# A change to a kernel

A Trainium2 kernel in raw Bass. Each change is traced through the code before it is run; then its result is given, and at the end why.

## The inputs

From the reference program:

~~~python
D_MODEL = 1024
BATCH = 1
SEQ = 1024
DEPTH = 1
DEC_BATCH = 8
DEC_SEQ = 4
PAST_LEN = 4096
PAGE_SIZE = 128
EPS = 1e-6
N_MEM = 256
SSD_HEADS = 8
SSD_HEAD_DIM = 64
SSD_WIDTH = SSD_HEADS * SSD_HEAD_DIM
SSD_GROUPS = 2
SSD_STATE = 128
SSD_CONV = 4
SSD_CHUNK = 128
SSD_CONV_DIM = SSD_WIDTH + 2 * SSD_GROUPS * SSD_STATE
ATT_HEADS = 8
ATT_KV_HEADS = 2
ATT_GROUP = ATT_HEADS // ATT_KV_HEADS
ATT_HEAD_DIM = 64
ATT_WIDTH = ATT_HEADS * ATT_HEAD_DIM
ATT_KV_WIDTH = ATT_KV_HEADS * ATT_HEAD_DIM
WINDOW = 128
ATT_SCALE = ATT_HEAD_DIM ** -0.5
MIX_WIDTH = SSD_WIDTH + ATT_WIDTH
X_HEADS = 4
X_HEAD_DIM = D_MODEL // X_HEADS
X_SCALE = X_HEAD_DIM ** -0.5
D_FF = -(-8 * D_MODEL // (3 * 256)) * 256
IN_SPLITS = (SSD_WIDTH, SSD_CONV_DIM, SSD_HEADS, ATT_WIDTH, ATT_KV_WIDTH, ATT_KV_WIDTH)
IN_DIM = sum(IN_SPLITS)
SPLIT_AT = tuple(int(s) for s in np.cumsum(IN_SPLITS)[:-1])
kernel_name = 'hymba_ssd_swa_sink_memxattn_step'
~~~

The reference program's inputs, by name, type and shape:

~~~text
x_prompt: float32 [1, 1024, 1024]
x_sample: float32 [8, 4, 1024]
state_ssm: float32 [1, 8, 8, 64, 128]
state_conv: float32 [1, 8, 3, 1024]
cache_win_k: float32 [1, 8, 128, 2, 64]
cache_win_v: float32 [1, 8, 128, 2, 64]
cache_mem_k: float32 [1, 8, 256, 4, 256]
cache_mem_v: float32 [1, 8, 256, 4, 256]
mem_prompt: float32 [1, 256, 1024]
g_mix_pre: float32 [1, 1024]
w_in: float32 [1, 1024, 2312]
conv_w: float32 [1, 4, 1024]
conv_b: float32 [1, 1024]
dt_bias: float32 [1, 8]
a_log: float32 [1, 8]
d_skip: float32 [1, 8]
g_ssd_norm: float32 [1, 512]
sinks: float32 [1, 8]
w_out: float32 [1, 1024, 1024]
g_mix_post: float32 [1, 1024]
g_x_pre: float32 [1, 1024]
w_xq: float32 [1, 1024, 1024]
g_mem: float32 [1, 1024]
w_xk: float32 [1, 1024, 1024]
w_xv: float32 [1, 1024, 1024]
w_xo: float32 [1, 1024, 1024]
g_x_post: float32 [1, 1024]
g_ffn_pre: float32 [1, 1024]
w_gate: float32 [1, 1024, 2816]
w_up: float32 [1, 1024, 2816]
w_down: float32 [1, 2816, 1024]
g_ffn_post: float32 [1, 1024]
~~~

## The kernel

This version passes the check below. Parts that the changes do not touch are left out, as marked.

~~~python
from contextlib import ExitStack
import concourse.bass as bass
from concourse import mybir
F32 = mybir.dt.float32
F32R = mybir.dt.float32r
ALU = mybir.AluOpType
ACT = mybir.ActivationFunctionType
ds = bass.ds
P = 128
D = 1024
KT = D // P
SEQ = 1024
# ... lines 13 to 25 left out
EPS = 1e-6
# ... lines 27 to 38 left out
def group_rows(t):
    return NS if t == NCH else P
# ... lines 41 to 155 left out
        at = window(c, 3, halves(3), ())
        for k in range(KT):
            do["memory"](MEM0 + 8 * (c - 6) + k, place(at, k))
def build_mixers(nc, spent, io, mixT, residual, ident, h_hi, h_lo, panels):
    ctx = ExitStack()
    with ctx:
        def sb(name, shape, dt=F32):
            return ctx.enter_context(nc.sbuf_tensor(name, shape, dt))
# ... lines 164 to 199 left out
        mhalf = sb("c_mhalf", [P, 9])
# ... lines 201 to 243 left out
        bank = [ctx.enter_context(nc.psum_tensor(f"bank{n}", [P, 512], F32)) for n in range(8)]
# ... lines 245 to 254 left out
        S = {n: sem(n) for n in names}
# ... lines 256 to 360 left out
        def _(pool):
# ... lines 362 to 430 left out
            def usq(c):
                pool.wait_ge(S["usq_done"], ready(2 * c + 1))
                pool.tensor_tensor(rsu[:], ssu[:], eps[:, 0:2], ALU.add).then_inc(S["um_done"], 1)
                pool.wait_ge(S["um_done"], ready(c))
                pool.tensor_tensor(rsu[:], rsu[:], mhalf[:, 0:2], ALU.pow).then_inc(S["ur_done"], 1)
# ... lines 436 to 449 left out
        def _(act):
# ... lines 451 to 486 left out
            def cv0(c, j0):
                g, i = place(c)
                acc = conv_place(where_of(c))[0]
                for j in range(j0, j0 + 4):
# ... lines 491 to 493 left out
                    act.activation(acc[:, j, :], proj[:, g % 2, j, P * i:P * i + P], ACT.Identity,
                                   bias=convb[:, j:j + 1], scale=convw[:, 0, j:j + 1]).then_inc(S["conv0_done"], 1)
# ... lines 496 to 499 left out
            def gates(c):
                g, i = place(c)
                act.wait_ge(S["zs_done"], ready(c - 1))
                act.activation(tz[:], proj[:, g % 2, T_Z:T_Z + 4, 3 + P * i:3 + P * i + P], ACT.Tanh, scale=0.5).then_inc(S["tanhz_done"], 1)
            def kq(c):
# ... lines 505 to 507 left out
                act.activation(qs[:], proj[:, g % 2, T_Q:T_Q + 4, cols], ACT.Copy, scale=0.125).then_inc(S["qs_done"], 1)
# ... lines 509 to 534 left out
            def usq(c):
                act.wait_ge(S["u_done"], ready(c))
                for q in range(2):
                    act.activation(un[:, 256 * q:256 * q + 256], yt[:, 256 * q:256 * q + 256], ACT.Square,
                                   scale=1.0 / 16, accum_out=ssu[:, q:q + 1]).then_inc(S["usq_done"], 1)
# ... lines 540 to 580 left out
            def start():
# ... lines 582 to 591 left out
                act.activation(convw[:].rearrange("p t k -> p (t k)"), bank[7][:, 0:32], ACT.Copy, scale=0.5).then_inc(S["cols_done"], 1)
                act.activation(convb[:], bank[7][:, 32:40], ACT.Copy, scale=0.5).then_inc(S["cols_done"], 1)
                act.activation(gssd[:], bank[7][:, 40:44], ACT.Copy).then_inc(S["cols_done"], 1)
                act.activation(dna[:, 0:8], nega[:], ACT.Exp).then_inc(S["cols_done"], 1)
                act.activation(dna[:, 8:16], nsink[:], ACT.Copy, scale=-1.0).then_inc(S["cols_done"], 1)
                act.wait_ge(S["cols_done"], ready(4))
                act.activation(nega[:], dna[:, 0:8], ACT.Copy, scale=-1.0).then_inc(S["cols_done"], 1)
# ... lines 599 to 606 left out
        def _(dve):
# ... lines 608 to 629 left out
            def dt_part(d, step):
# ... lines 631 to 635 left out
                if step == 0:
                    dve.wait_ge(S["dtT_done"], ready(2 * d + 1))
                    dve.wait_ge(S["adt_done"], ready(d - 1))
                    dve.tensor_tensor(v3(dx), v3(bank[4][:, 384:408]), bc(dtb[0:rows, :].rearrange("p (o n) -> p o n", o=1), [rows, chunks, 8]),
                                      ALU.add).then_inc(S["dt_steps"], 1)
                    dve.wait_ge(S["dt_steps"], ready(6 * d))
                    dve.scalar_tensor_tensor(v(dna), v(dx), -1.0, v(dx), ALU.mult, ALU.min).then_inc(S["dt_steps"], 1)
                elif step == 1:
                    dve.wait_ge(S["dt_exp"], ready(2 * d))
                    dve.tensor_scalar(v(du), v(de), 1.0, None, ALU.add).then_inc(S["dt_steps"], 1)
                    dve.wait_ge(S["dt_steps"], ready(6 * d + 2))
                    dve.tensor_scalar(v(dv), v(du), -1.0, 1e-30, ALU.add, ALU.max).then_inc(S["dt_steps"], 1)
# ... lines 648 to 651 left out
                else:
# ... lines 653 to 657 left out
                    dve.tensor_tensor(v(dl), v(dl), v(dv), ALU.add).then_inc(S["dt_steps2"], 1)
# ... lines 659 to 667 left out
            def tap(c, t):
# ... lines 669 to 676 left out
                dve.tensor_tensor(acc, acc, tc_, ALU.add).then_inc(S["conv_done"], 1)
# ... lines 678 to 686 left out
            def xc_(c):
# ... lines 688 to 690 left out
                dve.scalar_tensor_tensor(xc[:], tc_, 1.0, acc, ALU.add, ALU.mult).then_inc(S["xc_done"], 1)
# ... lines 692 to 714 left out
            def sc_(c, r):
# ... lines 716 to 719 left out
                for h in range(4):
                    q = 4 * r + h
                    dve.tensor_tensor_reduce(sc[:, h, :], bank[5 + h % 2][:, 256 * (h // 2):256 * (h // 2) + 256], mask[:],
                                             1.0, -3.0e38, ALU.add, ALU.max, mx[:, q:q + 1]).then_inc(S["msk_done"], 1)
# ... lines 724 to 739 left out
            def yd_(c):
# ... lines 741 to 743 left out
                dve.tensor_tensor(yt[:], bank[7][:], yd[:], ALU.add).then_inc(S["t_ydiag"], 1)
            def yo(c):
# ... lines 746 to 752 left out
                dve.tensor_tensor(yt[:], yt[:], un[:], ALU.add).then_inc(S["t_y"], 1)
# ... lines 754 to 756 left out
            def cs(c):
                dve.wait_ge(S["chst_done"], ready(c))
                dve.wait_ge(S["sdec_done"], ready(c))
                dve.tensor_tensor(st[:], bank[2][:], st[:], ALU.add).then_inc(S["state_done"], 1)
# ... lines 761 to 980 left out
def mix_samples(nc, spent, io, mixT, ident, B):
    R = NS
    proj, bank, w = B["proj"], B["bank"], B
# ... lines 984 to 1028 left out
    S, raw_full = w["S"], w["raw_full"]
# ... lines 1030 to 1050 left out
    at = {e: {n: k + 1 for k, n in enumerate(names)} for e, names in order.items()}
# ... lines 1052 to 1056 left out
    def after(e, name):
        return sems[e], at[e][name]
# ... lines 1059 to 1062 left out
    ctm_done, btm_done, stT_pe, stT_done, yoff_done, ch_done, sdec_done, snew_done = (
        sem(n) for n in "s_ctm s_btm s_stTpe s_stT s_yoff s_ch s_sdec s_snew".split())
# ... lines 1065 to 1109 left out
    def _(pool):
# ... lines 1111 to 1150 left out
        pool.tensor_tensor(rsu, ssu, w["eps"][0:R, 0:2], ALU.add).then_inc(*step("pool", "um"))
        pool.wait_ge(*after("pool", "um"))
        pool.tensor_tensor(rsu, rsu, w["mhalf"][0:R, 0:2], ALU.pow).then_inc(*step("pool", "ur"))
    @block.scalar
    def _(act):
# ... lines 1156 to 1188 left out
        act.activation(tz, proj[:, 0, T_Z:T_Z + 4, off:off + R], ACT.Tanh, scale=0.5).then_inc(*step("act", "tz"))
# ... lines 1190 to 1220 left out
        for q in range(2):
            act.activation(un[:, 256 * q:256 * q + 256], yt[:, 256 * q:256 * q + 256], ACT.Square, scale=1.0 / 16,
                           accum_out=ssu[:, q:q + 1]).then_inc(*step("act", f"sq{q}"))
# ... lines 1224 to 1258 left out
    def _(dve):
# ... lines 1260 to 1288 left out
        dve.scalar_tensor_tensor(xc, th, 1.0, acc, ALU.add, ALU.mult).then_inc(*step("dve", "xc"))
        dve.scalar_tensor_tensor(zs, tz, 1.0, proj[:, 0, T_Z:T_Z + 4, off:off + R], ALU.add, ALU.mult).then_inc(*step("dve", "zs"))
# ... lines 1291 to 1323 left out
        for n in range(NB):
# ... lines 1325 to 1334 left out
            dve.tensor_tensor(so[:, s], so[:, s], bank[5][:].rearrange("p (j n) -> p j n", j=4), ALU.add).then_inc(snew_done, 1)
# ... lines 1336 to 1539 left out
def walk(do):
    panel, post, prea, preb, split = do["panel"], do["post"], do["prea"], do["preb"], do["split"]
# ... lines 1542 to 1636 left out
def build_cross(nc, keep, io, xm, x_first, ots, gap, next_hi, next_lo, shared, ffn_raw, F, ident, spent, panels):
    ctx = ExitStack()
    with ctx:
        def sb(name, shape, dt=F32):
            return ctx.enter_context(nc.sbuf_tensor("b_" + name, shape, dt))
        def sem(name):
            return keep.enter_context(nc.semaphore("b_" + name))
# ... lines 1644 to 1648 left out
        ot = [F["ot_last"], xm[:, 0, :].rearrange("p (k n) -> p k n", n=384), ots]
# ... lines 1650 to 1665 left out
        mhalf = gap[:, 640:642]
# ... lines 1667 to 1670 left out
        bank = {n: ctx.enter_context(nc.psum_tensor(f"b_bank{n}", [P, 512], F32)) for n in (0, 1, 4, 5)}
        pair = {n: ctx.enter_context(nc.psum_tensor(f"b_pair{n}", [P, 1024], F32)) for n in (2, 6)}
        mixg = lambda g: xm[:, g, :].rearrange("p (k n) -> p k n", n=384)
        xt = lambda t: (xm[:, t // 3, :] if t > 2 else x_first[:])[:, D * (t % 3):D * (t % 3 + 1)]
        GAIN = dict(w=0, x=1, o=0, f=1)
# ... lines 1676 to 1690 left out
        S = {n: sem(n) for names in owners.values() for n in names.split()}
# ... lines 1692 to 1708 left out
        before = {v: k for k, v in turn.items()}
# ... lines 1710 to 1736 left out
        def _(sp):
# ... lines 1738 to 1751 left out
            for n in range(FIRST["w1"] + 2, NPANELS):
# ... lines 1753 to 1758 left out
                for stage, g in (("w0", 0), ("w1", 1), ("w2", 2)):
                    if n == FIRST[stage] + (4 if g == 2 else 7) if g else n == FIRST["w1"] + 4:
# ... lines 1761 to 1763 left out
                        for i in range(3):
                            t = 3 * g + i
                            sp.dma_start(xt(t)[0:group_rows(t)], io["x"](t)).then_inc(x_full[g], 16)
# ... lines 1767 to 1777 left out
            for t in range(6):
                sp.wait_ge(S["x_done"], ready(posts["o", t]))
                sp.dma_start(F["x_rows"][t], xt(t)).then_inc(x_stored[t // 3], 16)
        @block.gpsimd
        def _(pool):
            credit(pool, "pool")
            pool.memset(mhalf[:, 0:1], -0.5).then_inc(setup, 1)
            pool.memset(mhalf[:, 1:2], -1.0).then_inc(setup, 1)
# ... lines 1786 to 1797 left out
            def stat(n):
# ... lines 1799 to 1801 left out
                pool.tensor_scalar(mstat2[:, s], mstat[:, s, 0:1], 1.0 / D, EPS, ALU.mult, ALU.add).then_inc(S["ms_done"], 1)
                pool.wait_ge(S["ms_done"], ready(n))
                pool.tensor_tensor(mstat[:, s, 1:2], mstat2[:, s], mhalf[:, 0:1], ALU.pow).then_inc(S["rstd_done"], 1)
# ... lines 1805 to 1814 left out
            def split(g):
                if g == 2:
                    pool.wait_ge(S["oplo_done"], ready(part_of("w2", 3)))
                    pool.memset(xt(8), 0.0).then_inc(setup, 1)
                    pool.affine_select(out=rows, in_=rows, compare_op=ALU.is_ge, fill=0.0, base=0,
                                       pattern=[[-TS, NB], [1, NS]], channel_multiplier=0).then_inc(setup, 1)
                    pool.wait_ge(setup, 6)
                    pool.affine_select(out=rows, in_=rows, compare_op=ALU.is_ge, fill=0.0, base=TS - 1,
                                       pattern=[[TS, NB], [-1, NS]], channel_multiplier=0).then_inc(setup, 1)
                    pool.wait_ge(setup, 7)
            def sc(t, hf):
                s, h2 = t % 2, slice(2 * hf, 2 * hf + 2)
                pool.wait_ge(S["exp_done"], ready(2 * t + hf))
                pool.tensor_tensor(ri[:, s, h2], rsum[:, s, h2], bc(mhalf[:, 1:2], [P, 2]), ALU.pow).then_inc(S["ri_done"], 1)
# ... lines 1829 to 1838 left out
            def s_soft():
                pool.wait_ge(S["sexp_done"], ready(0))
                pool.tensor_tensor(sri[:], srs[:], mhalf[:, 1:2], ALU.pow).then_inc(S["spn_done"], 1)
# ... lines 1842 to 1848 left out
        def x_ready(eng, n, t):
            done = [i for (s, u), i in posts.items() if u == t and norms["post", s, u] < n]
            if done:
                eng.wait_ge(S["x_done"], ready(max(done)))
# ... lines 1853 to 1857 left out
        def _(act):
# ... lines 1859 to 1863 left out
            def panel(stage, j, inner):
# ... lines 1865 to 1869 left out
                act.activation(ot[OT_SLOT[stage]][:, j, 0:w], bank[n % 2][:, 0:w], ACT.Copy).then_inc(S["evac_done"], 1)
                if n + 2 < NPANELS:
                    hi(n + 2)
            def split(g):
                name = f"w{g}"
                w = GW[g]
                for i in range(4):
                    act.wait_ge(S["panel_done"], ready(last_panel_before(name)))
                    act.activation(op_hi[slot_of(name)][:, 2 * i:2 * i + 2, 0:w], mixg(g)[:, 2 * i:2 * i + 2, 0:w], ACT.Copy)\
                        .then_inc(S["ophi_done"], 1)
            def post(s, t):
# ... lines 1881 to 1883 left out
                act.wait_ge(S["x_done"], ready(posts[s, t] - 1))
                act.activation(tmp[:], pair[2][:], ACT.Square, accum_out=mstat[:, n % 4, 0:1]).then_inc(S["sq_done"], 1)
            def prea(s, t):
# ... lines 1887 to 1890 left out
                act.activation(hn[:], xt(t), ACT.Square, accum_out=mstat[:, n % 4, 0:1]).then_inc(S["sq_done"], 1)
            def preb(s, t):
# ... lines 1893 to 1903 left out
                act.activation(F["xT"](t), pair[2][:].rearrange("p (k n) -> p k n", k=KT), ACT.Copy).then_inc(xT_done, 1)
                act.activation(F["A_hi"][:, :, P * t:P * t + P], pair[2][:].rearrange("p (k n) -> p k n", k=KT), ACT.Copy)\
                    .then_inc(S["ophi_done"], 1)
            def sc(t, hf):
# ... lines 1908 to 1911 left out
                for h in range(2):
                    ins = act.activation(pm[:, 2 * hf + h], bank[4][:, NMEM * h:NMEM * h + NMEM], ACT.Exp,
                                         bias=nb[:, s, 2 * hf + h:2 * hf + h + 1], scale=1.0 / 16,
                                         accum_out=rsum[:, s, 2 * hf + h:2 * hf + h + 1])
                ins.then_inc(S["exp_done"], 1)
            def pt(t):
                act.wait_ge(S["pT_done"], ready(t))
                act.wait_ge(S["pv_done"], ready(t - 1))
                act.activation(pTs[0], pair[6][:, 0:512].rearrange("p (k n) -> p k n", k=4), ACT.Copy).then_inc(S["pta_done"], 1)
# ... lines 1921 to 1935 left out
            def s_turn():
                act.wait_ge(S["turn_done"], ready(turn["s", 0]))
                act.activation(spT, pair[2][:, 0:256].rearrange("p (m n) -> p m n", m=2), ACT.Copy).then_inc(S["spt_done"], 1)
# ... lines 1939 to 1950 left out
        def _(dve):
# ... lines 1952 to 1961 left out
            def split(g):
                name, w = f"w{g}", GW[g]
                for i in range(4):
                    k = slice(2 * i, 2 * i + 2)
                    dve.wait_ge(S["ophi_done"], ready(part_of(name, i)))
                    dve.tensor_tensor(op_lo[slot_of(name)][:, k, 0:w], mixg(g)[:, k, 0:w],
                                      op_hi[slot_of(name)][:, k, 0:w].bitcast(F32), ALU.subtract).then_inc(S["oplo_done"], 1)
            def post(s, t):
# ... lines 1970 to 1976 left out
                dve.tensor_tensor(xt(t), xt(t), tmp[:], ALU.add).then_inc(S["x_done"], 1)
# ... lines 1978 to 1996 left out
            def mem(kind, i):
                dve.wait_ge(S["turn_done"], ready(turn[kind, i]))
                dve.tensor_copy(mkT[:, :, P * i:P * i + P], pair[2][:].rearrange("p (k n) -> p k n", k=KT)).then_inc(S["memout_done"], 1)
# ... lines 2000 to 2007 left out
            def pt(t):
                dve.wait_ge(S["pT_done"], ready(t))
                dve.wait_ge(S["pv_done"], ready(t - 1))
                dve.tensor_copy(pTs[1], pair[6][:, 512:1024].rearrange("p (k n) -> p k n", k=4)).then_inc(S["ptd_done"], 1)
# ... lines 2012 to 2017 left out
            def k_turn(u):
                dve.wait_ge(S["natT_done"], ready(2 * u + 1))
                dve.wait_ge(S["ss_done"], ready(u - 1))
                dve.tensor_copy(kT[:, 4:8], pair[2][:, 512:1024].rearrange("p (k n) -> p k n", k=4)).then_inc(S["natd_done"], 1)
# ... lines 2022 to 2056 left out
        def _(pe):
# ... lines 2058 to 2073 left out
            def turned(u, srcs):
                pe.wait_ge(*turn_free(u - 1))
                for k, a in enumerate(srcs):
                    ins = pe.transpose(pair[2][:, P * k:P * k + P], a, ident[:])
                ins.then_inc(S["turn_done"], 1)
# ... lines 2079 to 2185 left out
NU = 3 * KT * 6
# ... lines 2187 to 2215 left out
def build_ffn(nc, keep, io, F, begun, ident):
    ctx = ExitStack()
    with ctx:
        def at(name, shape, offset, dt=F32):
            return nc.alloc_sbuf_tensor_at("f_" + name, shape, dt, offset=F["base"] + offset)
        def sem(name):
            return keep.enter_context(nc.semaphore("f_" + name))
        XF, RAW, PAN, OTL, HN, GAIN, TMP, SPARE, SHARED, GAP, NEXT = (F[n] for n in "XF RAW PAN OTL HN GAIN TMP SPARE SHARED GAP NEXT".split())
# ... lines 2224 to 2226 left out
        tmp = at("tmp", [P, D], TMP)
# ... lines 2228 to 2234 left out
        t1 = {p: at(f"t1_{p}", [P, 512], o) for p, o in enumerate((GAP, RAW + 20 * D, OTL + 4 * D, OTL + 6 * D, OTL + 10 * D))}
        t1_of = lambda p: t1[p if p < EARLY else 0]
        early = {p: at(f"c11_{p}", [P, 512], o) for p, o in enumerate((OTL, OTL + 2 * D, OTL + 8 * D, XF + 8 * D))}
# ... lines 2238 to 2240 left out
        tw = {n: at(n, [P, 4, P], o) for n, o in (("T1", HN), ("T2", HN + 2 * D), ("T3", TMP), ("T4", TMP + 2 * D))}
        sg = [at("sg0", [P, 4, 512], GAIN), at("sg1", [P, 4, 512], RAW + 8 * D)]
        uc = at("uc", [P, 3, 512], RAW + 16 * D)
        xs = at("xs", [P, KT, NS], NEXT + 32 * D)
        y4 = at("y4", [P, 256], SPARE)
        sgs = at("sgs", [P, 2, NS], SPARE + D)
# ... lines 2247 to 2252 stand in the diff
                                                                           PAN + 44 * D, 8 * D))]
        in_order = lambda a: a.rearrange("p (e h) n -> p e (h n)", h=2)
        part = lambda h: slice(384 * h, 384 * h + GROUP_A[h])
        held = lambda h, i: (held_at_1[i] if h else held_at_0[i % 3])[:, :, 0:GROUP_A[h]] if i < 9 else in_order(sg[i % 2][:])[:, :, part(h)]
        raw_d = [at(f"raw_d{n}", [P, KT, P], o) for n, o in enumerate((R2, R2 + 4 * D, RAW, RAW + 4 * D))]
        ot_half = [at("ot0", [P, 4, 384], 16 * D), at("ot1", [P, 4, 384], XF)]
        ot = lambda j: ot_half[j // 4][:, j % 4]
        gain_f = at("gain_f", [P, D], XF + 8 * D)
        xrow = [at(f"xrow{n}", [P, D], o) for n, o in enumerate((SHARED + 16 * D, 12 * D, NEXT + 6 * D))]
# ... lines 2262 to 2269 stand in the diff
        raw_full = [sem(f"raw_full{n}") for n in range(2)]
        rawd_full = [sem(f"rawd_full{n}") for n in range(4)]
        held_full = [sem(f"held_full{n}") for n in range(3)]
        next_full = [sem(f"next_full{n}") for n in range(9)]
        xrow_full = [sem(f"xrow_full{n}") for n in range(3)]
        y_stored = [sem(f"y_stored{n}") for n in range(3)]
        a_stored = [sem(f"a_stored{n}") for n in range(2)]
# ... lines 2277 to 2283 stand in the diff
                eng.wait_ge(S[name], n + 1)
        last_of = lambda p: AT[p, "P3"]
        place_of = lambda what, t: USES.index((what, t)) % 2
        def place_free(pe, what, t):
            n = USES.index((what, t)) - 2
# ... lines 2289 to 2291 left out
            if was == "post":
                after(pe, "scaled_done", u - 6)
# ... lines 2294 to 2302 left out
        def square_before(eng, what, t):
            n = SQUARES.index((what, t)) - 1
            if n >= 0:
                was, u = SQUARES[n]
                after(eng, *(("postsq", u - 6) if was == "post" else ("presq", NORMS.index(u))))
        def held_at(i):
            return chunk[i // 2], slice(2 * (i % 2), 2 * (i % 2) + 2)
# ... lines 2310 to 2316 left out
        def splits(s, split):
            for i in first_split.get(s, ()):
                split(0, i)
            for h, i in next_split.get(s, ()):
                split(h, i)
        scope = ExitStack()
        block = scope.enter_context(nc.Block())
        @block.sync
        def _(sp):
# ... lines 2326 to 2333 left out
            def load_held(i):
                after(sp, "alo_done", i - 3)
                sp.wait_ge(a_stored[i % 2], 16 * (i // 2 + 1))
                sp.dma_start(held(0, i), in_order(F["a_rows"][i])[:, :, part(0)]).then_inc(held_full[i % 3], 16)
            def load_next(h, i):
                if h == 2:
                    after(sp, "alo_done", PAIRS // 2 + i)
                elif i < 3:
                    after(sp, "alo_done", 6 + i)
# ... lines 2343 to 2345 left out
            def load_down(n):
                j, c = n // 3 % KT, n % 3
                kt = 2 * UNIT_K[2 * c]
                if n < 4:
                    p = PAIRS - 2 + n // 2
                    after(sp, "lo_done", last_of(p))
                    after(sp, "smp_done", p)
# ... lines 2353 to 2356 left out
            def load_rows(q):
                if q > 2:
                    sp.wait_ge(y_stored[q % 3], 16 * (q // 3))
                sp.dma_start(xrow[q % 3][:], F["x_rows"][POSTS[q]]).then_inc(xrow_full[q % 3], 16)
            def store(q):
                t = POSTS[q]
                after(sp, "x_done", 3 + q)
                sp.dma_start(io["y"](t), xrow[q % 3][0:group_rows(t)]).then_inc(y_stored[q % 3], 16)
# ... lines 2365 to 2368 left out
            for t in (6, 7, 8):
                after(sp, "x_done", t - 6)
# ... lines 2371 to 2378 left out
            for p in range(2, PAIRS):
                after(sp, "lo_done", last_of(p - 2))
                after(sp, "smp_done", p - 2)
                load(p)
                if p == 8:
                    sp.dma_start(gain_f[:], io["g_ffn_post"].rearrange("(o n) -> o n", o=1).broadcast_to([P, D])).then_inc(gain_full, 16)
# ... lines 2385 to 2397 left out
            for n in range(4, NU // 2):
                load_down(n)
                if 6 <= n < 24 and n % 2 == 0:
                    load_next(1, (n - 6) // 2)
                if 24 <= n < 27:
                    load_rows(n - 24)
                if 30 <= n < 48 and n % 2 == 0:
                    load_next(2, (n - 30) // 2)
# ... lines 2406 to 2411 stand in the diff
                store(q)
            for n in range(3):
                sp.wait_ge(y_stored[n], 48)
        @block.gpsimd
        def _(pool):
            pool.memset(mhalf[:], -0.5).then_inc(S["setup"], 1)
# ... lines 2418 to 2422 left out
            def stat(kind, n, used):
# ... lines 2424 to 2426 left out
                pool.tensor_scalar(a[:, 1:2], a[:, 0:1], 1.0 / D, EPS, ALU.mult, ALU.add).then_inc(S[kind + "ms"], 1)
                after(pool, kind + "ms", n)
                after(pool, used, n - 1)
                pool.tensor_tensor(a[:, 2:3], a[:, 1:2], mhalf[:], ALU.pow).then_inc(S[kind + "rs"], 1)
            def s2(t):
                x, cols = F["xT"](t - 4), slice(P * (t - 4), P * (t - 4) + P)
                after(pool, "fs_done", 2 * form_at(t))
                pool.tensor_tensor(full["S2"][:, :, cols], full["S1"][:, :, cols], x[:, 0:4], ALU.subtract).then_inc(S["s2_done"], 1)
            def s4(t):
                x, cols = F["xT"](t - 4), slice(P * (t - 4), P * (t - 4) + P)
                after(pool, "s2_done", form_at(t))
                pool.tensor_tensor(full["S4"][:, :, cols], x[:, 4:8], full["S2"][:, :, cols], ALU.subtract).then_inc(S["s4_done"], 1)
            none = lambda i: None
            do = dict(post=lambda t: stat("post", t - 6, "x_done"), norm=lambda t: stat("pre", NORMS.index(t), "hn_done"), s2=s2, s4=s4,
# ... lines 2441 to 2448 stand in the diff
            def weight(n):
                p, q = SEQUENCE[n]
                if q in ("P1", "P2"):
                    k = slice(0, 4) if q == "P1" else slice(4, 8)
                    if p < EARLY:
                        act.wait_ge(first_full[p % 2], 16 * (p // 2 + 1))
# ... lines 2455 to 2472 left out
            def prepare(n):
                if n < NG:
                    weight(n)
                elif n < NG + NU:
                    unit(n - NG)
            def split(h, i):
                (a, _), k = held_at(i)
                if i > 8:
                    after(act, "am1", i)
                    after(act, "am3", i)
                elif h:
                    act.wait_ge(next_full[i], 16 * h)
                else:
                    act.wait_ge(held_full[i % 3], 16 * (i // 3 + 1))
                after(act, "prod_done", held_free(h, i))
                act.activation(a[:, k, 0:GROUP_A[h]], held(h, i), ACT.Copy).then_inc(S["ahi_done"], 1)
                if h == 2:
                    after(act, "as_done", PAIRS // 2 - 1)
                    act.activation(a[:, k, 256:288], a_s[:, 2 * i:2 * i + 2], ACT.Copy).then_inc(S["as_hi_done"], 1)
            def post(t):
# ... lines 2493 to 2496 left out
                act.activation(junk[:], pair[place_of("post", t)][:], ACT.Square, accum_out=st["post"][:, 0:1]).then_inc(S["postsq"], 1)
            def norm(t):
# ... lines 2499 to 2501 left out
                if t > 5:
                    after(act, "x_done", t - 6)
                act.activation(junk[:], rows_of(t), ACT.Square, accum_out=st["pre"][:, 0:1]).then_inc(S["presq"], 1)
            def turn(t):
                after(act, "turnT", TURNS.index(t))
                src = pair[place_of("turn", t)][:]
# ... lines 2508 to 2513 left out
                cols = slice(P * (t - 4), P * (t - 4) + P)
# ... lines 2515 to 2524 left out
            def evict(n):
# ... lines 2526 to 2538 left out
                elif q == "P4":
                    after(act, "smp_done", p)
                    after(act, "st2_done", p - 1)
                    act.activation(y4[:], y_bank[:, 0:256], ACT.Copy).then_inc(S["y4_done"], 1)
# ... lines 2543 to 2550 left out
            def evict_gate(p):
# ... lines 2552 to 2554 left out
                after(act, "st2_done", p)
                after(act, "as_done", i - 1)
                act.activation(sgs[:], s_bank[:, 0:2 * NS].rearrange("p (e r) -> p e r", e=2), ACT.Silu).then_inc(S["sgs_done"], 1)
            def evict_down(jj):
# ... lines 2559 to 2562 left out
                act.activation(ot(j)[:, 0:GROUP_N[h]], bank[jj % 2][:, 0:GROUP_N[h]], ACT.Copy).then_inc(S["ot_done"], 1)
            def post_down(q):
                r = group_rows(POSTS[q])
                after(act, "postT", 3 + q)
                after(act, "postms", 2 + q)
                act.activation(sq_out[0:r], pair[q % 2][0:r], ACT.Square, accum_out=st["post"][0:r, 0:1]).then_inc(S["postsq"], 1)
# ... lines 2569 to 2574 left out
            for s in range(2 * EARLY, NG + 2):
# ... lines 2576 to 2583 left out
                if s <= NG:
                    splits(s, split)
            for u in range(NU):
                if u % 6 == 0 and u:
                    evict_down(u // 6 - 1)
                prepare(NG + u + 3)
                if u:
# ... lines 2591 to 2599 stand in the diff
            def combine(n):
                p, q = SEQUENCE[n]
                w = raw[p % 2]
                b11, b12, b21, b22 = w[:, 0:4, 0:P], w[:, 0:4, P:2 * P], w[:, 4:8, 0:P], w[:, 4:8, P:2 * P]
                if p and q in ("P6", "P7", "P4"):
                    after(dve, "lo_done", AT[p - 1, dict(P6="P5", P7="P7", P4="P4")[q]])
# ... lines 2606 to 2618 left out
            def lo(n):
                after(dve, "hi_done", n)
                s = n % RING
                if n < NG:
                    p, q = SEQUENCE[n]
                    if q in ("P1", "P2"):
                        k = slice(0, 4) if q == "P1" else slice(4, 8)
# ... lines 2626 to 2643 left out
            def split(h, i):
                x = PAIRS // 2 * h + i
                (a, b), k = held_at(i)
                after(dve, "ahi_done", x)
                if h == 2:
                    after(dve, "as_hi_done", i)
                    dve.tensor_tensor(b[:, k, 256:288], a_s[:, 2 * i:2 * i + 2], a[:, k, 256:288].bitcast(F32), ALU.subtract).then_inc(S["as_lo_done"], 1)
                cols = slice(0, GROUP_A[h])
                dve.tensor_tensor(b[:, k, cols], held(h, i), a[:, k, cols].bitcast(F32), ALU.subtract).then_inc(S["alo_done"], 1)
            def post(t):
                n = t - 6
                after(dve, "postsq", n)
                after(dve, "x_done", n - 1)
                dve.tensor_tensor(tmp[:], pair[place_of("post", t)][:], gain[:, 0], ALU.mult).then_inc(S["scaled_done"], 1)
                after(dve, "scaled_done", n)
                after(dve, "postrs", n)
                dve.scalar_tensor_tensor(rows_of(t), tmp[:], st["post"][:, 2:3], rows_of(t), ALU.mult, ALU.add).then_inc(S["x_done"], 1)
# ... lines 2661 to 2670 left out
            def turn(t):
# ... lines 2672 to 2676 left out
                dve.tensor_tensor(full["S1"][:, :, cols], a21, full["A22"][:, :, cols], ALU.add).then_inc(S["fs_done"], 1)
# ... lines 2678 to 2697 left out
            def out_of(p, q):
                n, i = AT[p, q], p // 2
                to = (lambda b: sg[i % 2][:, b]) if is_gate(p) else (lambda b: uc[:, b - 1])
                if q == "P6":
# ... lines 2702 to 2704 left out
                    dve.tensor_tensor(u2[:], t1_of(p)[:], bank[1][:], ALU.add).then_inc(S["out_done"], 1)
                elif q == "P7":
                    after(dve, "prod_done", n)
                    dve.tensor_tensor(u3[:], t1_of(p)[:], bank[1][:], ALU.add).then_inc(S["out_done"], 1)
                elif q == "P5":
# ... lines 2710 to 2715 left out
                    dve.tensor_tensor(to(3), u3[:], bank[2][:], ALU.add).then_inc(S["out_done"], 1)
# ... lines 2717 to 2719 left out
                elif q == "P3":
                    after(dve, "prod_done", n)
                    dve.tensor_tensor(to(2), u2[:], bank[2][:], ALU.add).then_inc(S["out_done"], 1)
# ... lines 2723 to 2733 left out
            def sample_up(p):
                i = p // 2
                after(dve, "st2_done", p)
                after(dve, "sgs_done", i)
                dve.tensor_tensor(a_s[:, 2 * i:2 * i + 2], sgs[:], s_bank[:, 0:2 * NS].rearrange("p (e r) -> p e r", e=2), ALU.mult)\
                    .then_inc(S["as_done"], 1)
            def post_down(q):
                t = POSTS[q]
                r = group_rows(t)
                after(dve, "postsq", 3 + q)
                after(dve, "x_done", 2 + q)
                dve.wait_ge(gain_full, 16)
                dve.tensor_tensor(scaled[0:r], pair[q % 2][0:r], gain_f[0:r], ALU.mult).then_inc(S["scaled_done"], 1)
                after(dve, "scaled_done", 3 + q)
                after(dve, "postrs", 3 + q)
                dve.wait_ge(xrow_full[q % 3], 16 * (q // 3 + 1))
                dve.scalar_tensor_tensor(xrow[q % 3][0:r], scaled[0:r], st["post"][0:r, 2:3], xrow[q % 3][0:r], ALU.mult, ALU.add)\
                    .then_inc(S["x_done"], 1)
# ... lines 2752 to 2755 left out
            for s in range(2 * EARLY, NG + 2):
# ... lines 2757 to 2766 left out
                if s <= NG:
                    splits(s, split)
            for u in range(NU):
                if u + 3 < NU:
                    lo(NG + u + 3)
                if u:
# ... lines 2773 to 2780 stand in the diff
                p, q = SEQUENCE[n]
                early_one = p < EARLY and q in ("P1", "P2")
                b = acc[q] if p > 3 or not early_one else p
                if p == 4 and q == "P1":
                    after(pe, "first_done", 0)
# ... lines 2786 to 2807 left out
                for k in range(4):
                    for m, (w, f) in enumerate(((ring_hi, f_hi), (ring_hi, f_lo), (ring_lo, f_hi))):
# ... lines 2810 to 2812 left out
            def sample(p):
                after(pe, "xs_done", 0)
                after(pe, "y4_done", p - 1)
# ... lines 2816 to 2818 left out
                ins.then_inc(S["smp_done"], 1)
            def sample_sum(p):
                i = p // 2
                after(pe, "stack_done", 3)
                after(pe, "y4_done", p)
                after(pe, *(("as_done", i - 1) if is_gate(p) else ("sgs_done", i)))
                for e in range(2):
                    ins = pe.matmul(s_bank[:, NS * e:NS * e + NS], y4[:, P * e:P * e + P], stack[:], start=True, stop=True, skip_group_check=True)
                ins.then_inc(S["st2_done"], 1)
            def unit(u):
                h, j, c = unit_of(u)
                n, b = NG + u, bank[(KT * h + j) % 2]
                if c == 0:
                    after(pe, "ot_done", KT * h + j - 2)
# ... lines 2833 to 2838 left out
                after(pe, "alo_done", PAIRS // 2 * h + (k0 + kt - 1) // 2)
                if h == 2:
                    after(pe, "as_lo_done", (k0 + kt - 1) // 2)
                for k in range(kt):
                    a_hi, a_lo = (a[:, (k0 + k) % 4, 0:GROUP_N[h]] for a in chunk[(k0 + k) // 4])
                    for m, (w, a) in enumerate(((ring_hi, a_hi), (ring_hi, a_lo), (ring_lo, a_hi))):
                        ins = pe.matmul(b[:, 0:GROUP_N[h]], w[:, n % RING, k, :], a, start=(c == 0 and k == 0 and m == 0), stop=(c == 5 and k == kt - 1 and m == 2))
                ins.then_inc(S["prod_done"], 1)
            def turned(to, srcs, done):
                for k, a in enumerate(srcs):
                    ins = pe.transpose(to[0:a.shape[-1], P * k:P * k + P], a, ident[:])
                ins.then_inc(S[done], 1)
            def post(t):
                place_free(pe, "post", t)
                c = P * (t - 6)
                turned(pair[place_of("post", t)], [ot_last[:, k, c:c + P] for k in range(KT)], "postT")
            def turn(t):
                place_free(pe, "turn", t)
                after(pe, "hn_done", NORMS.index(t))
                turned(pair[place_of("turn", t)], [hn[t][:, P * k:P * k + P] for k in range(KT)], "turnT")
            def post_down(q):
                t = POSTS[q]
                after(pe, "scaled_done", 3 + q - 2)
                if q == 0:
                    after(pe, "y4_done", PAIRS - 1)
                    after(pe, "as_done", PAIRS // 2 - 1)
                after(pe, "ot_done", KT * (t // 3) + KT - 1)
                c = P * (t % 3)
                turned(pair[q % 2], [ot(k)[:, c:c + group_rows(t)] for k in range(KT)], "postT")
# ... lines 2868 to 2874 left out
                if q == "P4":
                    sample(p)
                elif q == "P3":
                    sample_sum(p)
            for u in range(NU):
# ... lines 2880 to 2887 stand in the diff
        base = -(-nc.sbuf_base // 32) * 32
        xm = keep.enter_context(nc.sbuf_tensor("xm", [P, 3, 3 * D], F32))
        ident = keep.enter_context(nc.sbuf_tensor("ident", [P, P], F32))
        next_hi = keep.enter_context(nc.sbuf_tensor("next_hi", [P, KT, 384], F32R))
        next_lo = keep.enter_context(nc.sbuf_tensor("next_lo", [P, KT, 384], F32R))
        spent = []
        NEXT = 36 * D + 512
        GAP = NEXT + 33 * D
        XF, RAW, PAN = GAP + 3 * D, GAP + 15 * D, GAP + 37 * D
        OTL, GAIN = PAN + 52 * D, PAN + 68 * D
        at = base + PAN
# ... lines 2899 to 2902 left out
        ots = keep.enter_context(nc.sbuf_tensor("ots", [P, KT, 288], F32))
        gap = keep.enter_context(nc.sbuf_tensor("gap", [P, 768], F32))
        x_first = keep.enter_context(nc.sbuf_tensor("x_first", [P, 3 * D], F32))
        cross_raw = keep.enter_context(nc.sbuf_tensor("cross_raw", [P, FT * 2 * P], F32))
        shared = keep.enter_context(nc.sbuf_tensor("shared", [P, FT * P + 2 * D + 512], F32, side="right"))
        SHARED = nc.sbuf_top - base
        place = lambda name, shape, offset, dt=F32: nc.alloc_sbuf_tensor_at(name, shape, dt, offset=base + offset)
        firsts = place("first", [P, 2, KT, P], RAW)
        turned = [place(f"xT{t}", [P, KT, P], RAW + 8 * D + 4 * D * t if t < 3 else SHARED + 16 * D) for t in range(4)]
        x_rows = nc.dram_tensor("x_rows", [9, P, D], F32).ap()
        a_rows = nc.dram_tensor("a_rows", [FT // 2, P, 4, 512], F32).ap()
        F = dict(base=base, NEXT=NEXT, GAP=GAP, XF=XF, RAW=RAW, PAN=PAN, SPARE=PAN + 48 * D, OTL=OTL, HN=PAN + 64 * D, GAIN=GAIN,
                 TMP=PAN + 76 * D, SHARED=SHARED, xm=xm, x_rows=x_rows, a_rows=a_rows, xT=lambda t: turned[t][:], first=lambda p: firsts[:, p % 2],
                 columns=lambda p: io["w_up" if p % 2 else "w_gate"][:, 2 * P * (p // 2):2 * P * (p // 2) + 2 * P],
                 ot_last=place("ot_last", [P, KT, 384], OTL), gain=place("gain", [P, 2, D], GAIN),
# ... lines 2918 to 2929 left out
def _io(nc, arrays):
    io = {}
    for i, name in enumerate(_INS):
# ... lines 2933 to 2950 left out
~~~

## The check

Each version is built for the chip and then run in the instruction-level simulator with its race detector on. The run must end, and the outputs must be finite and agree with the reference within bounds. A version can fail by a data race, a semaphore race, a deadlock, NaN or inf, wrong values, a read of memory that it has not written, or a refusal by the build. The simulator fills memory that was never written with NaN and refuses most reads of bytes that still belong to an earlier tile.

## Change 1, to the kernel above

~~~diff
--- before.py
+++ after.py
@@ -2247,6 +2247,9 @@
         a_s = at("as", [P, FT, NS], SPARE + D + 256)
         stack = at("stack", [P, NS], GAP + 2 * D)
         mhalf = at("mhalf", [P, 1], GAP + 2 * D + 128)
+        most, rest = slice(0, D - P), slice(D - P, D)
+        last_st = [at(f"last_st{n}", [P, 4], GAP + 2 * D + 256 + 32 * n) for n in range(3)]
+        last_scaled = [at(f"last_scaled{n}", [P, D], o) for n, o in enumerate((TMP, OTL, OTL + 4 * D))]
         st = {k: at("st" + k, [P, 3], GAP + 2 * D + 160 + 32 * n) for n, k in enumerate(("pre", "post"))}
         held_at_0 = [at(f"held{n}", [P, 2, 384], OTL + 4 * D * n) for n in range(3)]
         held_at_1 = [at(f"next{n}", [P, 2, 384], o) for n, o in enumerate((OTL, OTL + 4 * D, OTL + 8 * D, R2 + 8 * D, RAW + 16 * D, PAN + 12 * D, PAN + 28 * D,
@@ -2262,8 +2265,11 @@
         sq_out, scaled = at("sq_out", [P, D], HN), at("scaled", [P, D], TMP)
         chunk_at = ((NEXT, NEXT + 16 * D), (PAN, PAN + 6 * D), (NEXT + 10 * D, NEXT + 26 * D), (PAN + 16 * D, PAN + 22 * D), (PAN + 32 * D, PAN + 38 * D), (0, 3 * D))
         chunk = [tuple(at(f"a{n}{e}", [P, 4 if n < 5 else 2, 384], o, F32R) for e, o in zip(("hi", "lo"), two)) for n, two in enumerate(chunk_at)]
-        bank = [ctx.enter_context(nc.psum_tensor(f"f_bank{n}", [P, 512], F32)) for n in range(4)]
+        bank = [ctx.enter_context(nc.psum_tensor(f"f_bank{n}", [P, 512], F32)) for n in range(2)]
+        far = ctx.enter_context(nc.psum_tensor("f_far", [P, 1024], F32))
+        bank += [far[:, 0:512], far[:, 512:1024]]
         pair = [ctx.enter_context(nc.psum_tensor(f"f_pair{n}", [P, 1024], F32)) for n in range(2)]
+        last_pair = (pair[0], pair[1], far)
         y_bank, s_bank = pair[0][:, 0:512], pair[0][:, 512:1024]
         acc = dict(P1=0, P2=0, P6=1, P7=1, P5=2, P3=2, P4=3)
         first_full, x_stored = begun["first_full"], begun["x_stored"]
@@ -2277,7 +2283,7 @@
         gain_full = sem("gain_full")
         names = """setup stack_done postT postsq postms postrs scaled_done x_done presq prems prers hn_done turnT turn_a xs_done
         fs_done s2_done s4_done fhi_done flo_done hi_done lo_done prod_done t1_done first_done t_done out_done silu1 silu3 am1 am3
-        smp_done y4_done st2_done sgs_done as_done ahi_done alo_done as_hi_done as_lo_done ot_done""".split()
+        smp_done y4_done st2_done sgs_done as_done ahi_done alo_done as_hi_done as_lo_done ot_done mostT restT most_sq rest_sq most_ms rest_ms last_rs most_done rest_done""".split()
         S = {n: sem(n) for n in names}
         def after(eng, name, n):
             if n >= 0:
@@ -2406,6 +2412,7 @@
                 if n in (32, 56):
                     for q in range(3):
                         store(3 * (n // 24 - 1) + q)
+                if n in (36, 60):
                     for q in range(3):
                         load_rows(3 * (n // 24) + q)
             for q in range(6, 9):
@@ -2441,8 +2448,19 @@
                       turn=none, weight=none, form=none)
             for s in HEAD:
                 head(s, do)
-            for q in range(9):
+            for q in range(6):
                 stat("post", 3 + q, "x_done")
+            for q in range(3):
+                a = last_st[q]
+                after(pool, "most_sq", q)
+                pool.tensor_scalar(a[:, 1:2], a[:, 0:1], 1.0 / D, EPS, ALU.mult, ALU.add).then_inc(S["most_ms"], 1)
+            for q in range(3):
+                a = last_st[q]
+                after(pool, "rest_sq", q)
+                after(pool, "most_ms", q)
+                pool.tensor_tensor(a[:, 2:3], a[:, 1:2], a[:, 2:3], ALU.add).then_inc(S["rest_ms"], 1)
+                after(pool, "rest_ms", q)
+                pool.tensor_tensor(a[:, 3:4], a[:, 2:3], mhalf[:], ALU.pow).then_inc(S["last_rs"], 1)
         @block.scalar
         def _(act):
             act.sem_inc(S["hi_done"], 2)
@@ -2591,9 +2609,21 @@
                     splits(NG + u, split)
                 if u in POST_AT:
                     post_down(POST_AT[u])
+                if u >= NU - 3:
+                    q = u - (NU - 3)
+                    r = group_rows(6 + q)
+                    after(act, "mostT", q)
+                    after(act, "postsq", 8)
+                    if q:
+                        after(act, "most_sq", q - 1)
+                    act.activation(sq_out[0:r, most], last_pair[q][0:r, most], ACT.Square, accum_out=last_st[q][0:r, 0:1]).then_inc(S["most_sq"], 1)
             evict_down(3 * KT - 1)
-            for q in range(6, 9):
-                post_down(q)
+            for q in range(3):
+                r = group_rows(6 + q)
+                after(act, "restT", q)
+                if q:
+                    after(act, "rest_sq", q - 1)
+                act.activation(sq_out[0:r, rest], last_pair[q][0:r, rest], ACT.Square, scale=1 / 32, accum_out=last_st[q][0:r, 2:3]).then_inc(S["rest_sq"], 1)
         @block.vector
         def _(dve):
             dve.sem_inc(S["lo_done"], 2)
@@ -2773,8 +2803,21 @@
                     splits(NG + u, split)
                 if u in POST_AT:
                     post_down(POST_AT[u])
-            for q in range(6, 9):
-                post_down(q)
+                if u >= NU - 3:
+                    q = u - (NU - 3)
+                    r = group_rows(6 + q)
+                    after(dve, "most_sq", q)
+                    after(dve, "x_done", 8)
+                    dve.tensor_tensor(last_scaled[q][0:r, most], last_pair[q][0:r, most], gain_f[0:r, most], ALU.mult).then_inc(S["most_done"], 1)
+            for q in range(3):
+                r = group_rows(6 + q)
+                after(dve, "rest_sq", q)
+                dve.tensor_tensor(last_scaled[q][0:r, rest], last_pair[q][0:r, rest], gain_f[0:r, rest], ALU.mult).then_inc(S["rest_done"], 1)
+                after(dve, "rest_done", q)
+                after(dve, "last_rs", q)
+                dve.wait_ge(xrow_full[q], 48)
+                dve.scalar_tensor_tensor(xrow[q][0:r], last_scaled[q][0:r], last_st[q][0:r, 3:4], xrow[q][0:r], ALU.mult, ALU.add)\
+                    .then_inc(S["x_done"], 1)
         @block.tensor
         def _(pe):
             def product(n):
@@ -2880,8 +2923,15 @@
                 if u in POST_AT:
                     post_down(POST_AT[u])
                 unit(u)
-            for q in range(6, 9):
-                post_down(q)
+                if u >= NU - 4 and u < NU - 1:
+                    q = u - (NU - 4)
+                    after(pe, "ot_done", 3 * KT - 2)
+                    after(pe, "scaled_done", 8)
+                    turned(last_pair[q], [ot(k)[:, P * q:P * q + group_rows(6 + q)] for k in range(KT - 1)], "mostT")
+            for q in range(3):
+                after(pe, "ot_done", 3 * KT - 1)
+                r = group_rows(6 + q)
+                pe.transpose(last_pair[q][0:r, rest], ot(KT - 1)[:, P * q:P * q + r], ident[:]).then_inc(S["restT"], 1)
         scope.close()
 def hymba_step(nc, io):
     with ExitStack() as keep:
~~~

### Trace

1. Hunks in order.
 - Allocation: `most` is columns 0:896 and `rest` 896:1024. `last_st[n]` is [P, 4] at GAP + 2D + 256 + 32n. `last_scaled` sits at TMP, OTL and OTL + 4D.
 - PSUM: `bank` keeps two tensors, and `far` [P, 1024] supplies banks 2 and 3. `last_pair` is pair 0, pair 1 and `far`.
 - Nine semaphores are added.
 - SP: `load_rows` moves from n = 32, 56 to n = 36, 60.
 - Pool: six `stat` calls, then two loops over `last_st`.
 - ACT: most-squares at u = 141, 142, 143, and rest-squares after `evict_down(23)`.
 - DVE: most-multiplies at the same u, then the rest and the final update.
 - PE: seven transposes per q at u = 140, 141, 142, and one each after the loop.

2. Space and aliasing. D is 1024 bytes as an offset unit. `stack` ends at GAP + 2D + 128, `mhalf` at +132, and the two `st` tensors start at +160 and +192 with 12 bytes each. `last_st` takes +256 to +336, inside the 3D of `gap`. `last_scaled` 1 and 2 cover OTL to OTL + 8D, formerly held slots. Those slots feed splits of group 2, which its early units consume; DVE's own `split` waits `ahi_done`, covering ACT's reads. By u = 142 that area is idle in the printed code. Slot 0 aliases `scaled`, whose last reader is `post_down(5)`. The line `after(dve, "x_done", 8)` waits for that reader's increment, so this closes.

3. SP. At n = 36, n // 24 is 1, giving q = 3, 4, 5; at n = 60 it is 2, giving q = 6, 7, 8. Each waits `y_stored[q % 3]` at 16 or 32, from stores issued earlier at n = 32 and 56. Each `xrow_full` reaches 48 after its third load, which matches `dve.wait_ge(xrow_full[q], 48)`. Final stores wait `x_done` indices 9 to 11; three head posts, six down posts and three new updates give 12 increments. No shortfall. The contents of `POSTS` are left out; the new code takes entry 6 + q to be row 6 + q.

4. First transposes. PE at u = 140 waits `ot_done` index 22. ACT supplies that at u = 138 by `evict_down(22)`, which needs only unit 137. Tiles k = 0 to 6 of group 2 are jj 16 to 22, so all are written. Unit 138 to 143 writes bank 1, since 23 % 2 is 1; it is not part of any `last_pair`. Is pair 0 or 1 still being read? `scaled_done` index 8 comes from `post_down(5)`, the last old multiply, which itself follows the square. `far` was last read by gate and up work before that multiply on DVE, or by ACT work before `evict_down(22)`. These writes are ordered. PE waits on nothing that waits on a later PE instruction, so no cycle appears.

5. Arithmetic and scratch. The most part is sum / 1024 + EPS. The rest is squared with scale 1/32, hence also divided by 1024, and added without a second EPS. The power goes to column 3, which DVE reads. `sq_out` is protected by `postsq` index 8 and by the q - 1 waits of each loop. Correct.

6. Partial rows. For q = 2, r is 32, and ACT writes only `last_st[2][0:32]` in columns 0 and 2. Pool then executes `pool.tensor_scalar(a[:, 1:2], a[:, 0:1], ...)` on all 128 partitions. Who writes rows 32 to 127? No line under that name does. The bytes alias floats 592 to 595 of `gap`; the lines that carve that part of `gap` are left out, as are any earlier tensors over those bytes. DVE reads only rows 0:r of column 3, so outputs do not depend on them. This is an open read of possibly unwritten memory, possible rather than shown.

7. The second transposes: `pe.transpose(last_pair[q][0:r, rest], ...)`. Columns 896:1024 lie in the second 2 KiB bank of each pair, columns 512:1023. The most-multiply on DVE reads `last_pair[q][0:r, most]`, columns 0:896, so 512:895 are in that same bank and on the same partitions. What orders PE's write after DVE's read? PE waits only `ot_done` index 23. ACT increments that in `evict_down(23)`, after the three most-squares, so ACT's reads are over. DVE's multiply waits for `most_sq` q and then signals `most_done`.

8. Is `most_done` awaited anywhere? In the diff it appears in the names and in the `.then_inc` alone, and it is new, so no omitted unchanged line uses it. Could another chain carry the order? Unit 143 needs `lo_done`, but DVE issues `lo(NG + 143)` at u = 140, ahead of the multiply at u = 141. `scaled_done` 8 also precedes. The printed waits before the last units name no later DVE work, and `evict_down(23)` depends on unit 143 and its slot. So nothing printed orders them.

9. By hand for q = 2: ACT finishes its square and posts `most_sq` 2. DVE may only now start an 896-element PSUM read, around a microsecond by the Trainium skill's cycle table (120 + FD at 0.96 GHz). ACT meanwhile does a 288-column evacuation of bank 1, well under half of that, and PE then issues three short transposes. The third can write the second bank of `far` while DVE is still in columns 512 to 895. The Trainium skill's PSUM page says a TensorE write and a VectorE read of one bank and quadrant collide even at disjoint columns, and that nothing arbitrates.

10. ACT's rest-square of the same q also reads that bank after `restT`, with no wait on `most_done`, so the DVE and ACT reads are a second unordered pair. The rest-multiply waits `rest_sq`, so it is ordered behind ACT.

11. Weighing: waits, counts, addresses and arithmetic are otherwise consistent. The unwritten rows in step 6 depend on unseen lines. The missing wait on `most_done` in steps 7 to 9 is a fault in printed lines, and its timing makes real overlap likely. The forecast is an unordered PSUM bank access between PE's `rest` transposes and DVE's `most` multiplies.

Verdict before the run: it fails with a data race (chance of passing: 24 in 100).

### Result

The version read memory that it had not written, or went out of bounds.

~~~text
RuntimeError: Attempt to read data for sbuf tensor f_last_st2_11373 (id: 149) accessed memory that's potentially conflicting with
  - gap (line 2954, 
~~~

## Trying a fix

Step 6 found this: `f_last_st2` is `last_st[2]`, and Pool reads 128 partitions where ACT wrote 32; the other 96 still belong to `gap`. Pool's operands need `0:r`. The unordered bank access of steps 7 to 10 is mended too, by a PE wait on `most_done`.

~~~diff
--- before.py
+++ after.py
@@ -2452,14 +2452,14 @@
                 stat("post", 3 + q, "x_done")
             for q in range(3):
-                a = last_st[q]
+                a = last_st[q][0:group_rows(6 + q)]
                 after(pool, "most_sq", q)
                 pool.tensor_scalar(a[:, 1:2], a[:, 0:1], 1.0 / D, EPS, ALU.mult, ALU.add).then_inc(S["most_ms"], 1)
             for q in range(3):
-                a = last_st[q]
+                a = last_st[q][0:group_rows(6 + q)]
                 after(pool, "rest_sq", q)
                 after(pool, "most_ms", q)
                 pool.tensor_tensor(a[:, 2:3], a[:, 1:2], a[:, 2:3], ALU.add).then_inc(S["rest_ms"], 1)
                 after(pool, "rest_ms", q)
-                pool.tensor_tensor(a[:, 3:4], a[:, 2:3], mhalf[:], ALU.pow).then_inc(S["last_rs"], 1)
+                pool.tensor_tensor(a[:, 3:4], a[:, 2:3], mhalf[0:group_rows(6 + q)], ALU.pow).then_inc(S["last_rs"], 1)
         @block.scalar
         def _(act):
@@ -2931,4 +2931,5 @@
             for q in range(3):
                 after(pe, "ot_done", 3 * KT - 1)
+                after(pe, "most_done", q)
                 r = group_rows(6 + q)
                 pe.transpose(last_pair[q][0:r, rest], ot(KT - 1)[:, P * q:P * q + r], ident[:]).then_inc(S["restT"], 1)
~~~

All three Pool instructions now stay on rows that ACT wrote, 32 for q = 2. The new wait puts PE's last transposes behind DVE's most-multiply, and through `restT` and `rest_sq` also orders the final update. That multiply needs only `most_sq`, fed by transposes issued earlier, so no cycle arises. The remaining risk is aliasing of the new tensors with tensors carved on left-out lines, which the first stop may have hidden. Chance of passing: 80 in 100.

The patched version passed the check.

The run confirms that with `0:r` operands the program ends with outputs in bounds; the patched version was not run on a chip. The patch cures the unwritten read. The wait on `most_done` was not tested alone, so the run does not prove it was needed for the check. It gives up the overlap of each last transpose with DVE's most-multiply of the same q, which share a bank. That multiply does not need only `most_sq`, as was said before the run: it also waits for `x_done` index 8, which DVE's own earlier `post_down(5)` raises, so there is still no cycle.

## Why change 1 failed

The deciding rule, from the check, is that for most reads, Pool's here among them, a tensor's bytes must be written under its own name before they are read, whatever an earlier tensor left there. Before the change, `stat` read `st["post"]`, whose rows the earlier `post` calls had written in full through `st["post"][:, 0:1]`.

On a chip the stale rows would feed only rows r and above, which DVE leaves unread, so this read offends only the checker; the PSUM hazard is separate.

The trace in hindsight. Step 6 found the fault and then let it go: "This is an open read of possibly unwritten memory, possible rather than shown". It left room for earlier tensors over those bytes, but an earlier tensor's data cannot excuse the read, since the check refuses bytes of an earlier tile. Outputs that do not depend on the rows do not excuse it either. Step 11 then held that it depends on unseen lines and ranked it below the unordered bank access, although it occurs on every schedule and Pool reaches it at `most_sq` 2, independently of the rest transposes.

Steps 7 to 9 named a second fault: the rest transposes wait for nothing that follows DVE's most-multiply. The patched version adds `after(pe, "most_done", q)`, so it lacks that fault; that it would have been reported here was not run. Step 10's ACT read is closed by the same line, through `restT`.

To carry over. When a loop over row groups has a short last group, and a fresh per-group tensor is written only in its first r rows, check that every reader, Pool's statistics included, is sliced to those rows, or that the other rows are written first under that tensor's name. Do not set such a read aside because the outputs do not depend on it.
